# A change to a kernel

A Trainium2 kernel in raw Bass. Each change is traced through the code before it is run; then its result is given, and at the end why.

## The inputs

From the reference program:

~~~python
D_MODEL = 1024
BATCH = 1
SEQ = 1024
DEPTH = 1
DEC_BATCH = 8
DEC_SEQ = 16
PAST_LEN = 1024
CHUNK = 64
GMLP_CHUNK = 128
GMLP_WIDTH = D_MODEL // 2
GMLP_HEADS = 4
GMLP_HEAD_DIM = GMLP_WIDTH // GMLP_HEADS
SSM_WIDTH = D_MODEL - GMLP_WIDTH
SSM_GROUP = 16
SSM_GROUPS = SSM_WIDTH // SSM_GROUP
SSM_STATE = 64
MIX_WIDTH = GMLP_WIDTH + SSM_WIDTH
IN_WIDTH = 2 * GMLP_WIDTH + SSM_WIDTH
N_EXPERTS = 16
N_EXPERT_GROUPS = 4
EXPERTS_PER_GROUP = N_EXPERTS // N_EXPERT_GROUPS
TOP_K = 2
D_EXPERT = D_MODEL // 2
EPS = 1e-6
DT_MIN = 1e-3
DT_MAX = 1e-1
kernel_name = 'hybrid_gmlp_s5_moe_stream_step'
F32 = jnp.float32
~~~

The reference program's inputs, by name, type and shape:

~~~text
x_prompt: float32 [1, 1024, 1024]
x_sample: float32 [8, 16, 1024]
c_prompt: float32 [1, 1024]
c_sample: float32 [8, 1024]
state_s5_re: float32 [1, 8, 32, 64]
state_s5_im: float32 [1, 8, 32, 64]
w_ada: float32 [1, 1024, 6144]
b_ada: float32 [1, 6144]
g_norm_mix: float32 [1, 1024]
g_norm_ffn: float32 [1, 1024]
w_in: float32 [1, 1024, 1536]
gmlp_v_gain: float32 [1, 512]
gmlp_w_spatial: float32 [1, 4, 128, 128]
gmlp_b_spatial: float32 [1, 4, 128]
s5_a_re: float32 [1, 32, 64]
s5_a_im: float32 [1, 32, 64]
s5_log_dt: float32 [1, 32]
s5_b_re: float32 [1, 32, 64, 16]
s5_b_im: float32 [1, 32, 64, 16]
s5_c_re: float32 [1, 32, 16, 64]
s5_c_im: float32 [1, 32, 16, 64]
s5_d: float32 [1, 32, 16]
s5_w_glu: float32 [1, 512, 512]
s5_b_glu: float32 [1, 512]
w_out: float32 [1, 1024, 1024]
w_router: float32 [1024, 16]
b_router: float32 [16]
w_gate: float32 [1, 16, 1024, 512]
w_up: float32 [1, 16, 1024, 512]
w_down: float32 [1, 16, 512, 1024]
g_final: float32 [1024]
~~~

## The kernel

This version passes the check below. Parts that the changes do not touch are left out, as marked.

~~~python
import math
from contextlib import ExitStack
import concourse.bass as bass
from concourse import mybir
ALU = mybir.AluOpType
ACT = mybir.ActivationFunctionType
AX = mybir.AxisListType
F32 = mybir.dt.float32
I32 = mybir.dt.int32
BF16 = mybir.dt.bfloat16
F32R = mybir.dt.float32r
P = 128
D = 1024
KD = D // P
SEQ, DB, DS = 1024, 8, 16
NT = (SEQ + DB * DS) // P
TP = SEQ // P
TOK = NT * P
NC = 1 + DB
GW = D // 2
GH = 4
KG = GW // P
SG, SQ, SS = 32, 16, 64
PR = SG // 2
L = 8
CH = TOK // L
CP = SEQ // L
SB = 2
NE, NG, EG = 16, 4, 4
DE = D // 2
KE = DE // P
BN = 192
HB = BN // 2
CAP = TOK
ROUNDS = CAP // BN
EXTRA = 2 * TOK // (BN + 1)
MAXB = NE + EXTRA
SLOTS, SLW = 2 * KE + KE, D
EPS = 1e-6
PI = math.pi
TWO_PI_HI = 6.28125
TWO_PI_MID = 0.0019340515136718750
TWO_PI_LO = 2 * math.pi - TWO_PI_HI - TWO_PI_MID
assert CAP % BN == 0 and L * SQ == P
def hybrid_step(nc, x_prompt, x_sample, c_prompt, c_sample, state_re, state_im, w_ada, b_ada, g_mix, g_ffn,
# ... lines 46 to 49 left out
    with ctx:
        def sb(name, shape, dt=F32):
            return ctx.enter_context(nc.sbuf_tensor(name, shape, dt))
        def sem(name):
            return ctx.enter_context(nc.semaphore(name))
        ctx.enter_context(nc.allow_non_contiguous_dma(reason="small parameter tables"))
        ub_d = nc.dram_tensor("ub_scratch", (GW, L, CH), F32).ap()
        y_d = nc.dram_tensor("y_scratch", (GW, L, CH), F32).ap()
        h2_d = nc.dram_tensor("h2_scratch", (TOK, D), F32).ap()
        list_d = nc.dram_tensor("list_scratch", (MAXB * BN, 1), I32).ap()
        ys_d = nc.dram_tensor("expert_rows", (MAXB * BN, D), F32).ap()
        sizes = dict(RA=9216, RB=4608, RC=4608, RD=2304, RE=4608, RF=4608, RG=4096, RT=2560, RW=12288)
        arena_at = -(-nc.sbuf_base // 32) * 32
        arena = sb("arena", [P, sum(sizes.values())])
# ... lines 64 to 68 left out
        def area(region, start, *shape, parts=P):
            n = math.prod(shape)
            a = off[region] + start
            flat = arena[0:parts, a:a + n]
            if len(shape) == 1:
                return flat
            names = ["i", "j", "k", "l"][:len(shape)]
            return flat.rearrange("p (" + " ".join(names) + ") -> p " + " ".join(names),
                                  **dict(zip(names[1:], shape[1:])))
        ring = area("RW", 0, 3, KD, 512)
        hT = area("RA", 0, KD, TOK)
        H = area("RA", 0, 2, PR, CH)
        Y = area("RA", 4608, SG, CH)
        dtmp = area("RC", 0, SG, SQ)
        uT = area("RB", 0, KG, TOK)
        vn = area("RC", 0, NT, GW)
        bT = area("RC", 0, KG, TOK)
        ubT = area("RD", 0, 2, L, CH)
        U = area("RE", 0, SG, CH)
        yT = area("RE", 0, KG, L * CH)
        W = area("RF", 0, 2, PR, L + 1, SQ)
        X1 = area("RE", 0, NT, D)
        MT = area("RG", 0, SG, P)
        xin = [area("RT", 0, D), area("RT", D, D), area("RC", 0, D), area("RC", D, D)]
        rows = area("RB", 0, 2, P)
        arow = area("RB", 256, 2, P)
        srow = area("RB", 512, 2, P)
        crow = area("RB", 768, 4, P)
        wsrow = area("RB", 1280, GH, P)
        junk_x = area("RB", 2304, 512).bitcast(BF16)
        junk_h = area("RT", 2048, 512).bitcast(BF16)
        zf = area("RD", 2048, 256)
        vgain = area("RD", 1536, GW)
        bsp = area("RD", 512, GH, P)
        smp = area("RT", 1024, 6, PR, DB)
        cc = area("RT", 2048, 2, PR, SQ)
        arows = area("RD", 1024, 512, parts=NC)
        EH = area("RT", 512, 2, PR, SS)
# ... lines 107 to 110 left out
        KT = area("RE", 0, SG, P, parts=SQ)
# ... lines 112 to 123 left out
        XR = area("RB", 0, 2, D, parts=HB)
        OUT = area("RB", 2048, 2, D, parts=HB)
# ... lines 126 to 129 left out
        def rounded(name, region, start, *shape, dt=F32R):
            return nc.alloc_sbuf_tensor_at(name, [P, *shape], dt, offset=arena_at + 4 * (off[region] + start))
# ... lines 132 to 147 left out
        WO_PIECES = [(0, 0), (0, 2), (0, 4), (0, 6), (1, 4), (1, 6), (1, 0), (1, 2)]
        SLICE_ORDER = [("gate", 0), ("up", 0), ("gate", 1), ("up", 1), ("gate", 2), ("up", 2), ("gate", 3), ("up", 3)] \
            + [("down", f) for f in range(KE)]
        YA = area("RW", 0, 4, 2, D)
# ... lines 152 to 154 left out
        ident = sb("ident", [P, P])
# ... lines 156 to 163 left out
        LP = sb("LP", [P, 2, PR, L + 1])
        LR = sb("LR", [P, 2, PR, L])
# ... lines 166 to 170 left out
        dq = sb("dq", [SQ, SG])
        fs = sb("fs", [P, 2, NC, PR])
        st = sb("st", [P, 6, NT])
# ... lines 174 to 199 left out
        B = [ctx.enter_context(nc.psum_tensor(f"bank{i}", [P, 512], F32)) for i in range(8)]
# ... lines 201 to 212 left out
        S = {n: sem(n) for n in names}
        LDS = [sem(f"ld_slice{n}") for n in range(SLOTS)]
        block = ctx.enter_context(nc.Block())
        def chained(eng, s):
            count = [0]
            def link(ins):
                count[0] += 1
                ins.then_inc(s, 1)
                eng.wait_ge(s, count[0])
            return link
        def cols(w, c):
            return w.rearrange("(k p) n -> p k n", p=P)[:, :, c * 512:(c + 1) * 512]
        ORDER = [("ada", c) for c in range(4)] + [("in", 2), ("in", 1), ("in", 0)] \
            + [("ada", c) for c in range(4, 12)] + [("glu", 0), ("out", 0), ("out", 1)]
        WSRC = {"ada": w_ada[0], "in": w_in[0], "glu": w_glu[0], "out": w_out[0]}
        place = {item: n for n, item in enumerate(ORDER)}
        LDW = [S["ld_w0"], S["ld_w1"], S["ld_w2"]]
        assert [place[item] % 3 for item in (("glu", 0), ("out", 0), ("out", 1), ("in", 1))] == [0, 1, 2, 2]
        def arrived(eng, item):
            n = place[item]
            eng.wait_ge(LDW[n % 3], 16 * (n // 3 + 1))
            return ring[:, n % 3]
        def ada_bank(c):
            return B[(4 if c < 4 else 0) + c % 2]
        x_rows = x_prompt[0].rearrange("(t p) d -> t p d", p=P)
        xs_rows = x_sample.rearrange("b s d -> (b s) d")
        def x_tile(t):
            return x_rows[t] if t < TP else xs_rows
        def c_rows(eng, r, c_in):
            for h in range(2):
                for gg in range(8):
                    src = c_in[0, 16 * h + 2 * gg:16 * h + 2 * gg + 2].rearrange("a q p -> q a p")
                    eng.dma_start(crow[16 * gg:16 * gg + 16, 2 * r + h].rearrange("q (a p) -> q a p", a=2), src).then_inc(S["ld_c"], 16)
        def y_store(eng, pos):
            eng.dma_start(y_d[:, pos].rearrange("(g q) c -> q g c", q=SQ), Y[SQ * pos:SQ * pos + SQ]).then_inc(S["y_out"], 16)
        @block.sync
        def _(sp):
            sp.dma_start(rows[0:8, 0], c_prompt.rearrange("a (k p) -> (a k) p", p=P)).then_inc(S["ld_vec"], 16)
            sp.dma_start(rows[8:72, 0], c_sample.rearrange("a (k p) -> (a k) p", p=P)).then_inc(S["ld_vec"], 16)
            for n in range(3):
                kind, c = ORDER[n]
                sp.dma_start(ring[:, n], cols(WSRC[kind], c)).then_inc(LDW[n], 16)
                if n == 0:
                    sp.dma_start(rows[0:48, 1], b_ada.rearrange("a (k p) -> (a k) p", p=P)).then_inc(S["ld_mlp"], 16)
                    sp.dma_start(rows[48:56, 1], g_mix.rearrange("a (k p) -> (a k) p", p=P)).then_inc(S["ld_mlp"], 16)
                    sp.dma_start(rows[56:64, 1], g_ffn.rearrange("a (k p) -> (a k) p", p=P)).then_inc(S["ld_mlp"], 16)
                    sp.dma_start(rows[64:68, 1], b_glu.rearrange("a (k p) -> (a k) p", p=P)).then_inc(S["ld_mlp"], 16)
            for n in range(3, len(ORDER)):
                if n == place["ada", 5]:
                    sp.wait_ge(S["kt_done"], 1)
                    sp.wait_ge(S["zeroed"], 1)
                    for s in range(L):
                        sp.dma_start(MT[SQ * s:SQ * s + SQ, :, SQ * s:P], KT[:, :, 0:P - SQ * s]).then_inc(S["mt_placed"], 16)
                    sp.wait_ge(S["mt_placed"], 16 * L)
                    sp.wait_ge(S["ub_out0"], 16 * KG // 2)
                    sp.wait_ge(S["ub_out1"], 16 * KG // 2)
                    for s in range(L):
                        sp.dma_start(U[SQ * s:SQ * s + SQ], ub_d[:, s].rearrange("(g q) c -> q g c", q=SQ)).then_inc(S["u_in"], 16)
                kind, c = ORDER[n]
                sp.wait_ge(S["ring_used"], n - 2)
# ... lines 273 to 281 left out
            def slices(e, used):
                for n, (kind, f) in enumerate(SLICE_ORDER):
                    if used is not None:
                        sp.wait_ge(S["w_used"], used + n + 1)
                    if kind == "down":
                        sp.dma_start(w_raw[n], w_down[0, e].rearrange("a (f p) n -> p (a f) n", p=P)[:, f]).then_inc(LDS[n], 16)
                    else:
                        w = w_gate if kind == "gate" else w_up
                        src = w[0, e].rearrange("a (k p) n -> p (a k) n", p=P)[:, :, P * f:P * f + P]
                        sp.dma_start(w_raw[n].rearrange("p (k n) -> p k n", k=KD), src).then_inc(LDS[n], 16)
# ... lines 292 to 309 left out
        def _(gp):
# ... lines 311 to 318 left out
            g.affine_select(out=tri[:, :], in_=tri[:, :], compare_op=ALU.is_gt, fill=0.0, base=0,
                            pattern=[[1, P]], channel_multiplier=-1).then_inc(S["consts"], 1)
            gp.dma_start(arow[0:PR, 0], a_re[0].rearrange("(g a) p -> g (a p)", a=2)).then_inc(S["ld_s5"], 16)
            gp.dma_start(arow[0:PR, 1], a_im[0].rearrange("(g a) p -> g (a p)", a=2)).then_inc(S["ld_s5"], 16)
            for r, (s_in, b_in) in enumerate(((state_re, b_re), (state_im, b_im))):
                gp.dma_start(srow[:, r], s_in[0].rearrange("b (g a) p -> (b g) (a p)", a=2)).then_inc(S["ld_s5"], 16)
                gp.dma_start(bnat[:, r], b_in[0].rearrange("(g a) p q -> (a p) g q", a=2)).then_inc(S["ld_s5"], 16)
            for a in range(2):
                gp.dma_start(q[SS * a:SS * a + SS, 0], log_dt[0].rearrange("(g a) -> a g", a=2)[a].partition_broadcast(SS)).then_inc(S["ld_s5"], 16)
            gp.dma_start(dq[:, :], d_skip[0].rearrange("g q -> q g")).then_inc(S["ld_s5"], 16)
            c_rows(gp, 0, c_re)
            c_rows(gp, 1, c_im)
# ... lines 331 to 338 left out
            for s in range(PR // SB):
                sl = slice(SB * s, SB * s + SB)
                if s == 0:
                    gp.wait_ge(S["xt_ps"], NT)
                    gp.wait_ge(S["e_done"], 1)
                    gp.wait_ge(S["ub_out0"], 16 * KG // 2)
# ... lines 345 to 367 left out
            gp.dma_start(ys_d[NE * BN:MAXB * BN].rearrange("(p a) (b n) -> p (a b) n", p=64, n=256),
                         zf[0:64].unsqueeze(1).to_broadcast([64, EXTRA * BN // 64 * 4, 256])).then_inc(S["ys_zero"], 16)
            gp.wait_ge(S["list_out"], 16)
            gp.wait_ge(S["h2_out0"], 16 * 5)
            gp.wait_ge(S["h2_out1"], 16 * 4)
            def rows_of_block(first):
                gp.dma_start(idx[:, :], list_d[first].rearrange("(h p) a -> p (h a)", p=HB)).then_inc(S["idx_in"], 16)
            def gather_rows():
                for h in range(2):
                    gp.indirect_dma_start(out=XR[:, h], out_offset=None, in_=h2_d,
                                          in_offset=bass.IndirectOffsetOnAxis(ap=idx[:, h:h + 1], axis=0)).then_inc(S["rows_in"], 16)
# ... lines 379 to 396 left out
            def gather_choices(t):
                if t >= 4:
                    gp.wait_ge(S["comb_used"], t - 3)
                for k in range(2):
                    gp.indirect_dma_start(out=YA[:, t % 4, k], out_offset=None, in_=ys_d,
                                          in_offset=bass.IndirectOffsetOnAxis(ap=lst[:, k, t:t + 1], axis=0)).then_inc(S[f"comb_in{t % 4}"], 16)
# ... lines 403 to 410 left out
        @block.scalar
        def _(act):
            a = nc.scalar
            lk = chained(act, S["chain_s"])
            act.dma_start(wsrow, w_sp[0].rearrange("h i j -> i h j")).then_inc(S["ld_mlp"], 16)
            act.dma_start(wr[:, :, :], w_router.rearrange("(k p) n -> p k n", p=P)).then_inc(S["ld_mlp"], 16)
            act.dma_start(brt[:, :], b_router.partition_broadcast(P)).then_inc(S["ld_mlp"], 16)
            def x_sumsq(t):
                act.wait_ge(S[f"ld_x{t % 4}"], 16 * (t // 4 + 1))
                lk(a.activation(junk_x, xin[t % 4], ACT.Square, accum_out=st[:, 0, t:t + 1]))
                a.activation(st[:, 1, t:t + 1], st[:, 0, t:t + 1], ACT.Sqrt, scale=1.0 / D, bias=eps[:, 0:1]).then_inc(S["sq_done"], 1)
            def x_next(t):
                act.wait_ge(S["xt_ps"], t + 1)
                act.dma_start(xin[t % 4], x_tile(t + 4)).then_inc(S[f"ld_x{t % 4}"], 16)
            def modulation_rows(c):
                act.wait_ge(S["ring_used"], place["ada", c] + 1)
                if c:
                    act.wait_ge(S["ada_ps"], c)
                a.copy(arows, ada_bank(c)[0:NC, :]).then_inc(S["ada_rows"], 1)
            act.wait_ge(S["cols_t"], 1)
            a.activation(cT[:, :, :], B[0][:, 128:200].rearrange("p (j k) -> p j k", k=KD), ACT.Silu).then_inc(S["cond_done"], 1)
            for t in range(4):
                act.dma_start(xin[t], x_tile(t)).then_inc(S[f"ld_x{t}"], 16)
            act.wait_ge(S["ws_t"], 1)
            a.copy(wT[:, :, :], B[3][:, :].rearrange("p (h i) -> p h i", h=GH)).then_inc(S["ws_done"], 1)
            act.wait_ge(S["consts"], 3)
            x_sumsq(0)
            x_sumsq(1)
            modulation_rows(0)
            act.wait_ge(S["vec_t"], 1)
            a.copy(vecT[:, :], B[6][:, 0:68]).then_inc(S["cond_done"], 1)
            x_sumsq(2)
            modulation_rows(1)
            x_sumsq(3)
            x_next(0)
            modulation_rows(2)
            x_next(1)
            modulation_rows(3)
            x_sumsq(4)
            act.wait_ge(S["am_done"], 1)
            for t in range(NT):
                act.wait_ge(S["xt_ps"], t + 1)
                if 2 <= t and t + 4 < NT:
                    x_next(t)
                if t < TP:
                    for k in range(4, KD):
                        last = a.activation(hT[:, k, P * t:P * t + P], B[2 * (t % 2) + k // 4][:, P * (k % 4):P * (k % 4) + P],
                                            ACT.Identity, scale=Am[:, k, 0:1], bias=modT[:, k, 0:1])
                    last.then_inc(S["ht_sb_s"], 1)
                if t == 0 or 3 <= t and t + 3 < NT:
                    x_sumsq(5 if t == 0 else t + 3)
            act.wait_ge(S["s5_t"], 1)
            a.copy(aT[:, :, :], B[6][:, 0:32].rearrange("p (r g) -> p r g", r=2)).then_inc(S["cond_t"], 1)
            a.copy(h0[:, :, :, :], B[6][:, 128:384].rearrange("p (r b g) -> p r b g", r=2, b=DB)).then_inc(S["cond_t"], 1)
            a.copy(cc, B[7][:, :].rearrange("p (r g q) -> p r g q", r=2, g=PR)).then_inc(S["cond_t"], 1)
            act.wait_ge(S["ld_s5"], 16 * 9)
            a.activation(q[:, 1], q[:, 0], ACT.Exp).then_inc(S["dt_in"], 1)
            act.wait_ge(S["mg_in"], 1)
            a.activation(q[:, 4], q[:, 2], ACT.Exp).then_inc(S["dt_in"], 1)
            a.activation(q[:, 5], q[:, 2], ACT.Exp, scale=float(L)).then_inc(S["dt_in"], 1)
# ... lines 471 to 473 left out
            def v_weights_high(k):
                a.copy(wv_hi[:, k], wv_raw[:, k]).then_inc(S["wv_hi_done"], 1)
            def v_columns_high(t):
                if t >= 2:
                    act.wait_ge(S["v_ps"], t - 1)
                a.copy(hm_hi[:, t % 2], hT[:, :, P * t:P * t + P]).then_inc(S["hmh_done"], 1)
            for n in range(12):
                j, tb = divmod(n, 3)
                act.wait_ge(S["ub_ps"], n + 1)
                if tb == 0 and j >= 2:
                    act.wait_ge(S[f"ub_out{j % 2}"], 16 * (j // 2))
                a.copy(ubT[:, j % 2, :, 48 * tb:48 * tb + 48],
                       B[4 + n % 4][:, 0:384].rearrange("p (c s) -> p s c", s=L)).then_inc(S["ub_sb"], 1)
                if tb == 2:
                    act.wait_ge(S["ub_sb"], n + 1)
                    act.dma_start(ub_d[P * j:P * j + P], ubT[:, j % 2]).then_inc(S[f"ub_out{j % 2}"], 16)
                if n == 6:
                    act.wait_ge(S["w_table"], 1)
                    arrived(act, ("in", 1))
                if n >= 6:
                    v_weights_high(n - 6)
            v_weights_high(6)
            v_weights_high(7)
            for n in range(SG // 8):
                act.wait_ge(S["kt_ps"], n + 1)
                for o in range(2):
                    last = a.copy(KT[:, 8 * n + o:8 * n + 8:2], B[4 + 2 * (n % 2) + o][0:SQ, :].rearrange("p (g m) -> p g m", g=4))
                last.then_inc(S["kt_sb"], 1)
            act.wait_ge(S["ht_sb_v"], NT)
            v_columns_high(0)
            v_columns_high(1)
            for t in range(NT):
                act.wait_ge(S["v_ps"], t + 1)
                if t + 2 < NT:
                    v_columns_high(t + 2)
                a.activation(vn[:, t], B[4 + (12 + t) % 4][:, :], ACT.Gelu_apprx_tanh).then_inc(S["v_gelu"], 1)
            act.dma_start(vgain, v_gain[0].partition_broadcast(P)).then_inc(S["ld_gain"], 16)
            act.dma_start(bsp, b_sp[0].partition_broadcast(P)).then_inc(S["ld_gain"], 16)
            act.wait_ge(S["stats_v"], NT)
            a.activation(st[:, 2], st[:, 3], ACT.Sqrt, bias=eps[:, 0:1]).then_inc(S["std_v"], 1)
            for n in range(12):
                j, tb = divmod(n, 3)
# ... lines 516 to 555 left out
            def widen(dst, src, first):
                a.copy(dst.rearrange("p (k b s) -> p k b s", k=KD, b=DB),
                       src[:, first:first + KD, 1:NC].unsqueeze(3).to_broadcast([P, KD, DB, DS])).then_inc(S["wide_in"], 1)
            for n, (src, first) in ((1, (Af, 0)), (3, (modT, 24)), (5, (modT, 16))):
                widen(bc[:, n], src, first)
# ... lines 561 to 565 left out
            def wo_high(piece):
                h, k = WO_PIECES[piece]
                a.copy(wo_hi[h][:, k:k + 2], wo_raw[h][:, k:k + 2]).then_inc(S["wo_hi_done"], 1)
            def m_high(t):
                if t >= 2:
                    act.wait_ge(S["wo_ps"], 2 * t - 2)
                a.copy(m_hi[:, t % 2, 0:KG], uT[:, :, P * t:P * t + P])
                a.copy(m_hi[:, t % 2, KG:KD], bT[:, :, P * t:P * t + P]).then_inc(S["mh_done"], 1)
# ... lines 574 to 593 left out
            def h2_columns(t):
                act.wait_ge(S["h2t_ps"], t + 1)
                if t >= 2:
                    act.wait_ge(S["lg_ps"], t - 1)
                for h in range(2):
                    last = a.copy(h2T[:, t % 2, 4 * h:4 * h + 4], B[h][:, :].rearrange("p (k m) -> p k m", k=4))
                last.then_inc(S["h2t_sb"], 1)
                act.dma_start(h2_d[P * t:P * t + P], h2r[:, t % 2]).then_inc(S[f"h2_out{t % 2}"], 16)
            for t in range(NT):
                act.wait_ge(S["x1_done"], t + 1)
                lk(a.activation(junk_h, X1[:, t], ACT.Square, accum_out=st[:, 0, t:t + 1]))
                a.activation(st[:, 1, t:t + 1], st[:, 0, t:t + 1], ACT.Sqrt, scale=1.0 / D, bias=eps[:, 0:1]).then_inc(S["ss_done"], 1)
                if t:
                    h2_columns(t - 1)
# ... lines 608 to 620 left out
            def high_parts(i, *slots):
                for n in slots:
                    act.wait_ge(LDS[n], 16 * i + 16)
                    a.copy(w_hi[n], w_raw[n]).then_inc(S["hi_done"], 1)
# ... lines 625 to 630 left out
            def rows_to_columns(i, h):
                act.wait_ge(S["xt2_ps"], 2 * i + h + 1)
                for m in range(2):
                    last = a.copy(x_hl[:, 4 * m:4 * m + 4, 0, HB * h:HB * h + HB],
                                  B[2 * h + m][:, 0:4 * HB].rearrange("p (k n) -> p k n", k=4))
                last.then_inc(S["xh_done"], 1)
# ... lines 637 to 659 left out
            def first_choice(t):
                act.wait_ge(S[f"comb_in{t % 4}"], 32 * (t // 4) + 32)
                a.activation(YA[:, t % 4, 0], YA[:, t % 4, 0], ACT.Copy, scale=gates[:, 0, t:t + 1]).then_inc(S["comb_scaled"], 1)
            first_choice(0)
            first_choice(1)
            for t in range(NT):
                act.wait_ge(S["fin_ss"], t + 1)
                lk(a.activation(junk_h, X1[:, t], ACT.Square, accum_out=st[:, 0, t:t + 1]))
                a.activation(st[:, 1, t:t + 1], st[:, 0, t:t + 1], ACT.Sqrt, scale=1.0 / D, bias=eps[:, 0:1]).then_inc(S["fin_rs"], 1)
                if t + 2 < NT:
                    first_choice(t + 2)
                act.wait_ge(S["rs_done"], t + 1)
                if t >= 4:
                    act.wait_ge(S[f"y_done{t % 4}"], 16 * (t // 4))
                a.activation(fin[:, t % 4], X1[:, t], ACT.Copy, scale=st[:, 4, t:t + 1]).then_inc(S["fin_scaled"], 1)
        @block.tensor
        def _(pe):
            T = nc.tensor
            pe.wait_ge(S["consts"], 1)
            pe.wait_ge(S["ld_vec"], 16 * 2)
            T.transpose(B[0][:, 128:200], rows[0:72, 0], ident[0:72, 0:72]).then_inc(S["cols_t"], 1)
            pe.wait_ge(S["ld_mlp"], 16 * 7)
            for h in range(GH):
                last = T.transpose(B[3][:, P * h:P * h + P], wsrow[:, h], ident[:, :])
            last.then_inc(S["ws_t"], 1)
            def modulation(c):
                w = arrived(pe, ("ada", c))
                if c >= 2:
                    pe.wait_ge(S["ada_sb"], c - 1)
                for k in range(KD):
                    last = T.matmul(ada_bank(c)[0:NC, :], cT[:, :, k], w[:, k], start=(k == 0), stop=(k == KD - 1))
                last.then_inc(S["ring_used"], 1)
            def modulation_turned(c):
                pe.wait_ge(S["ada_rows"], c + 1)
                for j in range(4):
                    last = T.transpose(ada_bank(c)[:, NC * j:NC * j + NC], arows[:, P * j:P * j + P], ident[0:NC, 0:NC])
                last.then_inc(S["ada_ps"], 1)
            def turned(x, t, banks):
                for k in range(KD):
                    last = T.transpose(B[banks + k // 4][:, P * (k % 4):P * (k % 4) + P], x[:, P * k:P * k + P], ident[:, :])
                return last
            def x_turned(t):
                pe.wait_ge(S["x_norm"], t + 1)
                if t >= 2:
                    pe.wait_ge(S["ht_sb_v"], t - 1)
                    pe.wait_ge(S["ht_sb_s"], t - 1)
                turned(xin[t % 4], t, 2 * (t % 2)).then_inc(S["xt_ps"], 1)
            T.transpose(B[6][:, 0:68], rows[0:68, 1], ident[0:68, 0:68]).then_inc(S["vec_t"], 1)
            pe.wait_ge(S["cond_done"], 1)
            pe.wait_ge(S["ws_done"], 1)
            modulation(0)
            modulation(1)
            modulation_turned(0)
            x_turned(0)
            modulation(2)
            modulation_turned(1)
            x_turned(1)
            modulation(3)
            modulation_turned(2)
            modulation_turned(3)
            for t in range(2, NT):
                x_turned(t)
            pe.wait_ge(S["ld_s5"], 16 * 9)
            pe.wait_ge(S["ld_c"], 16 * 32)
            pe.wait_ge(S["cond_done"], 2)
            for r in range(2):
                T.transpose(B[6][:, PR * r:PR * r + PR], arow[0:PR, r], ident[0:PR, 0:PR])
# ... lines 727 to 733 left out
            for n in range(12):
                j, tb = divmod(n, 3)
                if n < 3:
                    pe.wait_ge(S["ht_sb_v"], 3 * (n + 1))
                    pe.wait_ge(S["ht_sb_s"], min(TP, 3 * (n + 1)))
                if n >= 4:
# ... lines 740 to 748 left out
            for g in range(SG):
                n, gp, lo = g // 8, g // 2, SS * (g % 2)
                if g % 8 == 0 and n >= 2:
                    pe.wait_ge(S["kt_sb"], n - 1)
                for r in range(2):
                    last = T.matmul(B[4 + 2 * (n % 2) + g % 2][0:SQ, P * (gp % 4):P * (gp % 4) + P], bb[lo:lo + SS, r, gp, :],
# ... lines 755 to 757 left out
            pe.wait_ge(S["wv_lo_done"], KD)
            pe.wait_ge(S["kt_sb"], SG // 8)
            for t in range(NT):
                if t >= 4:
# ... lines 762 to 785 left out
            def g_turned(s):
                pe.wait_ge(S["g_nat"], s + 1)
                if s >= 2:
                    pe.wait_ge(S["g_sb"], s - 1)
                for r in range(2):
                    for i in range(SB):
                        last = T.transpose(B[2 + s % 2][:, P * (SB * r + i):P * (SB * r + i) + P],
                                           gnat[:, r, i].rearrange("p l q -> p (l q)"), ident[:, :])
                last.then_inc(S["g_ps"], 1)
# ... lines 795 to 811 left out
            def mix(t):
                if t >= 2:
                    pe.wait_ge(S["mix_sb"], t - 1)
                for h in range(GH):
                    last = T.matmul(B[t % 2][:, P * h:P * h + P], vn[:, t, P * h:P * h + P], (wT if t < TP else wS)[:, h],
                                    start=True, stop=True)
                last.then_inc(S["mix_ps"], 1)
# ... lines 819 to 847 left out
            def spread(n, src, first, own, banks=0):
                if n >= 2:
                    pe.wait_ge(S["bc_sb"], min(n - 1, 6))
                if n % 2:
                    pe.wait_ge(S["wide_in"], n // 2 + 1)
                for k in range(KD):
                    col = src[:, first + k]
                    wide = col[:, 0:1].to_broadcast([P, P]) if n % 2 == 0 else own[:, P * k:P * k + P]
                    last = T.transpose(B[banks + 2 * (n % 2) + k // 4][:, P * (k % 4):P * (k % 4) + P], wide, ident[:, :])
                last.then_inc(S["bc_ps"], 1)
# ... lines 858 to 875 left out
            def h2_turn(t):
                pe.wait_ge(S["h2_rows"], t + 1)
                if t:
                    pe.wait_ge(S["h2t_sb"], t)
                turned(h2r[:, t % 2], t, 0).then_inc(S["h2t_ps"], 1)
            def router(t):
                pe.wait_ge(S["h2t_sb"], t + 1)
                for k in range(KD):
                    last = T.matmul(B[2][:, NE * t:NE * t + NE], h2T[:, t % 2, k], wr[:, k], start=(k == 0), stop=(k == KD - 1))
                last.then_inc(S["lg_ps"], 1)
# ... lines 886 to 934 left out
            def turn_rows(i):
                pe.wait_ge(S["rows_in"], 32 * i + 32)
                for h in range(2):
                    for k in range(KD):
                        last = T.transpose(B[2 * h + k // 4][:, HB * (k % 4):HB * (k % 4) + HB], XR[:, h, P * k:P * k + P],
                                           ident[0:HB, 0:HB])
                    last.then_inc(S["xt2_ps"], 1)
# ... lines 942 to 944 left out
            def products(o, w_h, w_l, k, first, last):
                T.matmul(o[:, 0:2 * BN], w_h, x_hl[:, k].rearrange("p r n -> p (r n)"), start=first, stop=False)
                return T.matmul(o[:, 0:BN], w_l, x_hl[:, k, 0], start=False, stop=last)
            def block_on_pe(i, more):
                pe.wait_ge(S["xt2_sb"], 2 * i + 2)
                for f in range(KE):
                    for m, (bank, name) in enumerate(((f % 2, "gate_ps"), (2 + f % 2, "up_ps"))):
                        n = 2 * f + m
                        pe.wait_ge(S["lo_done"], SLOTS * i + n + 1)
                        if m == 0:
                            pe.wait_ge(S["he_done"], KE * i + (f if f >= 2 else 1))
                        for k in range(KD):
                            last = products(B[bank], w_hi[n][:, P * k:P * k + P], w_lo[n][:, P * k:P * k + P], k, k == 0, k == KD - 1)
# ... lines 958 to 983 left out
        def _(dve):
            v = nc.vector
            lk = chained(dve, S["chain_v"])
            def tt(o, a, b, op):
                return v.tensor_tensor(o, a, b, op)
            dve.wait_ge(S["ws_done"], 1)
            v.memset(wT[64:P, :, 0:64], 0.0).then_inc(S["ws_done"], 1)
            def cmul(o, x, y, t):
                lk(tt(t[0], x[0], y[0], ALU.mult))
                lk(tt(t[1], x[1], y[1], ALU.mult))
                lk(tt(o[0], t[0], t[1], ALU.subtract))
                lk(tt(t[0], x[0], y[1], ALU.mult))
                lk(tt(t[1], x[1], y[0], ALU.mult))
                lk(tt(o[1], t[0], t[1], ALU.add))
            def modulation(c):
                dve.wait_ge(S["ada_ps"], c + 1)
                tt(modT[:, 4 * c:4 * c + 4], ada_bank(c)[:, 0:4 * NC].rearrange("p (j c) -> p j c", j=4),
                   vecT[:, 4 * c:4 * c + 4].unsqueeze(2).to_broadcast([P, 4, NC]), ALU.add).then_inc(S["ada_sb"], 1)
            def x_normalised(t):
                dve.wait_ge(S["sq_done"], t + 1)
                lk(v.reciprocal(st[:, 4, t:t + 1], st[:, 1, t:t + 1]))
                v.tensor_scalar(xin[t % 4], xin[t % 4], st[:, 4, t:t + 1], None, ALU.mult).then_inc(S["x_norm"], 1)
            x_normalised(0)
            x_normalised(1)
            dve.wait_ge(S["cond_done"], 2)
            for c in range(4):
                modulation(c)
                if c < 2:
                    x_normalised(c + 2)
            x_normalised(4)
            dve.wait_ge(S["ada_sb"], 4)
            v.scalar_tensor_tensor(out=Am[:, :, :], in0=modT[:, 8:16], scalar=1.0,
                                   in1=vecT[:, 48:56].unsqueeze(2).to_broadcast([P, KD, NC]),
                                   op0=ALU.add, op1=ALU.mult).then_inc(S["am_done"], 1)
            for t in range(NT):
                dve.wait_ge(S["xt_ps"], t + 1)
                dve.wait_ge(S["am_done"], 1)
                if t < TP:
                    for k in range(4):
                        last = v.tensor_scalar(hT[:, k, P * t:P * t + P], B[2 * (t % 2) + k // 4][:, P * (k % 4):P * (k % 4) + P],
                                               Am[:, k, 0:1], modT[:, k, 0:1], ALU.mult, ALU.add)
                else:
                    for k in range(KD):
                        src = B[2 * (t % 2) + k // 4][:, P * (k % 4):P * (k % 4) + P].rearrange("p (b s) -> p b s", b=DB)
                        o = hT[:, k, P * t:P * t + P].rearrange("p (b s) -> p b s", b=DB)
                        lk(tt(o, src, Am[:, k, 1:NC].unsqueeze(2).to_broadcast([P, DB, DS]), ALU.mult))
                        last = tt(o, o, modT[:, k, 1:NC].unsqueeze(2).to_broadcast([P, DB, DS]), ALU.add)
                last.then_inc(S["ht_sb_v"], 1)
                if t == 0 or 3 <= t and t + 3 < NT:
                    x_normalised(5 if t == 0 else t + 3)
            dve.wait_ge(S["cond_t"], 3)
            dve.wait_ge(S["dt_in"], 1)
            tt(q[:, 2], aT[:, 0], q[:, 1], ALU.mult).then_inc(S["mg_in"], 1)
            lk(tt(q[:, 3], aT[:, 1], q[:, 1], ALU.mult))
            lk(v.tensor_scalar(q[:, 10], q[:, 3], 1.0 / (2 * PI), None, ALU.mult))
            lk(v.tensor_copy(qi[:, :], q[:, 10]))
            lk(v.tensor_copy(q[:, 10], qi[:, :]))
            for part in (TWO_PI_HI, TWO_PI_MID, TWO_PI_LO):
                lk(v.scalar_tensor_tensor(out=q[:, 3], in0=q[:, 10], scalar=-part, in1=q[:, 3], op0=ALU.mult, op1=ALU.add))
            def wrap(x):
                for op, lim, add in ((ALU.is_gt, PI, -2 * PI), (ALU.is_lt, -PI, 2 * PI)):
                    lk(v.tensor_scalar(q[:, 10], x, lim, add, op, ALU.mult))
                    lk(tt(x, x, q[:, 10], ALU.add))
# ... lines 1047 to 1069 left out
            def square(c, s, t0, t1):
                lk(tt(t0, c, c, ALU.mult))
                lk(tt(t1, s, s, ALU.mult))
                lk(v.scalar_tensor_tensor(out=s, in0=s, scalar=2.0, in1=c, op0=ALU.mult, op1=ALU.mult))
                lk(tt(c, t0, t1, ALU.subtract))
                lk(tt(t0, c, c, ALU.mult))
                lk(tt(t1, s, s, ALU.mult))
                lk(tt(t0, t0, t1, ALU.add))
                lk(v.tensor_scalar(t0, t0, -0.5, 1.5, ALU.mult, ALU.add))
                lk(tt(c, c, t0, ALU.mult))
                lk(tt(s, s, t0, ALU.mult))
# ... lines 1081 to 1096 left out
            cmul((bb[:, 0], bb[:, 1]), (bnat[:, 0], bnat[:, 1]), coef,
                 tuple(wtmp2[:, :, r, :] for r in range(2)))
            wide = [P, PR, L + 1, SQ]
            lam = tuple(LP[:, r].unsqueeze(3).to_broadcast(wide) for r in range(2))
            cx = tuple(cc[:, r].unsqueeze(2).to_broadcast(wide) for r in range(2))
            lk(tt(wtmp, lam[0], cx[0], ALU.mult))
            lk(tt(wtmp2, lam[1], cx[1], ALU.mult))
            lk(tt(W[:, 0], wtmp, wtmp2, ALU.subtract))
            lk(tt(wtmp, lam[1], cx[0], ALU.mult))
            lk(tt(wtmp2, lam[0], cx[1], ALU.mult))
            v.scalar_tensor_tensor(out=W[:, 1], in0=wtmp, scalar=-1.0, in1=wtmp2, op0=ALU.mult,
                                   op1=ALU.subtract).then_inc(S["w_table"], 1)
            for k in range(KD):
                dve.wait_ge(S["wv_hi_done"], k + 1)
                tt(wv_lo[:, k], wv_raw[:, k], wv_hi[:, k], ALU.subtract).then_inc(S["wv_lo_done"], 1)
            dve.wait_ge(S["kt_sb"], 4)
            dve.wait_ge(S["ld_s5"], 16 * 9)
            dd = dtmp[0:SQ]
            lk(tt(dd, ident[0:SQ, 0:SQ].unsqueeze(1).to_broadcast([SQ, SG, SQ]), dq[:, :].unsqueeze(2).to_broadcast([SQ, SG, SQ]), ALU.mult))
            tt(KT[:, :, 0:SQ], KT[:, :, 0:SQ], dd, ALU.add).then_inc(S["kt_done"], 1)
            def v_columns_low(t):
                dve.wait_ge(S["hmh_done"], t + 1)
                tt(hm_lo[:, t % 2], hT[:, :, P * t:P * t + P], hm_hi[:, t % 2], ALU.subtract).then_inc(S["hml_done"], 1)
            for r in range(2):
                dve.wait_ge(S[f"ub_out{r}"], 16 * KG // 2)
            v_columns_low(0)
            v_columns_low(1)
            for t in range(NT):
                if t + 2 < NT:
                    v_columns_low(t + 2)
                dve.wait_ge(S["v_gelu"], t + 1)
                lk(v.bn_stats(bn6[:, t % 2], vn[:, t]))
                lk(v.bn_aggr(mv[:, t], bn6[:, t % 2]))
                v.tensor_copy(st[:, 3, t:t + 1], mv[:, t, 1:2]).then_inc(S["stats_v"], 1)
            dve.wait_ge(S["std_v"], 1)
            dve.wait_ge(S["ld_gain"], 32)
            lk(v.reciprocal(st[:, 5], st[:, 2]))
            for t in range(NT):
                lk(v.tensor_scalar(vn[:, t], vn[:, t], mv[:, t, 0:1], st[:, 5, t:t + 1], ALU.subtract, ALU.mult))
                last = tt(vn[:, t], vn[:, t], vgain, ALU.mult)
            last.then_inc(S["v_done"], 1)
            E = tuple(H[:, r, :, 0:P] for r in range(2))
# ... lines 1139 to 1218 left out
            def wo_low(piece):
                h, k = WO_PIECES[piece]
                dve.wait_ge(S["wo_hi_done"], piece + 1)
                tt(wo_lo[h][:, k:k + 2], wo_raw[h][:, k:k + 2], wo_hi[h][:, k:k + 2], ALU.subtract).then_inc(S["wo_lo_done"], 1)
            def m_low(t):
                dve.wait_ge(S["mh_done"], t + 1)
                sl = slice(P * t, P * t + P)
                tt(u_lo[:, :, sl], uT[:, :, sl], m_hi[:, t % 2, 0:KG], ALU.subtract)
                tt(b_lo[:, :, sl], bT[:, :, sl], m_hi[:, t % 2, KG:KD], ALU.subtract).then_inc(S["ml_done"], 1)
# ... lines 1228 to 1265 left out
            def low_parts(i, *slots):
                for n in slots:
                    dve.wait_ge(S["hi_done"], SLOTS * i + n + 1)
                    tt(w_lo[n], w_raw[n], w_hi[n], ALU.subtract).then_inc(S["lo_done"], 1)
# ... lines 1270 to 1284 left out
            def rank(o, x, t, w):
                for i in range(4):
                    lk(v.memset(o[:, :, i], float(i)))
                for d in (1, 2, 3):
                    lk(tt(t[:, :, 0:4 - d], x[:, :, d:4], x[:, :, 0:4 - d], ALU.is_gt))
                    lk(tt(o[:, :, 0:4 - d], o[:, :, 0:4 - d], t[:, :, 0:4 - d], ALU.add))
                    lk(tt(o[:, :, d:4], o[:, :, d:4], t[:, :, 0:4 - d], ALU.subtract))
# ... lines 1292 to 1337 left out
            for c in range(0, 2 * NT, 3):
                tt(at_place[:, c:c + 3], places[:, :].unsqueeze(1).to_broadcast([P, 3, BN]),
                   pos[:, c:c + 3].unsqueeze(2).to_broadcast([P, 3, BN]), ALU.is_equal).then_inc(S["place_done"], 1)
            low_parts(0, 0, 1)
            dve.wait_ge(S["list_ps"], 1)
# ... lines 1343 to 1367 left out
            def both_halves(o, bank):
                return v.tensor_reduce(o, bank[:, 0:2 * BN].rearrange("p (r n) -> p n r", r=2), AX.X, ALU.add)
            def columns_low(i, h):
                dve.wait_ge(S["xh_done"], 2 * i + h + 1)
                for m in range(2):
                    sl = slice(HB * h, HB * h + HB)
                    last = tt(x_hl[:, 4 * m:4 * m + 4, 1, sl], B[2 * h + m][:, 0:4 * HB].rearrange("p (k n) -> p k n", k=4),
                              x_hl[:, 4 * m:4 * m + 4, 0, sl], ALU.subtract)
                last.then_inc(S["xt2_sb"], 1)
# ... lines 1377 to 1419 left out
            def combined(t):
                dve.wait_ge(S["comb_scaled"], t + 1)
                y0, y1 = YA[:, t % 4, 0], YA[:, t % 4, 1]
                lk(v.scalar_tensor_tensor(out=y0, in0=y1, scalar=gates[:, 1, t:t + 1], in1=y0, op0=ALU.mult, op1=ALU.add))
                lk(tt(y0, y0, gfb[:, 0 if t < TP else 1], ALU.mult))
                tt(X1[:, t], X1[:, t], y0, ALU.add).then_inc(S["fin_ss"], 1)
            combined(0)
            for t in range(NT):
# ... lines 1428 to 1431 left out
                dve.wait_ge(S["fin_rs"], t + 1)
                v.reciprocal(st[:, 4, t:t + 1], st[:, 1, t:t + 1]).then_inc(S["rs_done"], 1)
_INS = ['x_prompt', 'x_sample', 'c_prompt', 'c_sample', 'state_s5_re', 'state_s5_im', 'w_ada', 'b_ada', 'g_norm_mix',
        'g_norm_ffn', 'w_in', 'gmlp_v_gain', 'gmlp_w_spatial', 'gmlp_b_spatial', 's5_a_re', 's5_a_im', 's5_log_dt',
        's5_b_re', 's5_b_im', 's5_c_re', 's5_c_im', 's5_d', 's5_w_glu', 's5_b_glu', 'w_out', 'w_router', 'b_router',
        'w_gate', 'w_up', 'w_down', 'g_final']
_OUTS = [(1, SEQ, D), (DB, DS, D), (1, 1, SG, SS), (1, 1, SG, SS), (1, DB, SG, SS), (1, DB, SG, SS), (1, DB, DS, GW)]
def kernel(**inputs):
# ... lines 1440 to 1445 left out
    for name in _INS:
        a = _np.ascontiguousarray(inputs[name])
        arrays[f"in_{name}_dram"] = a
        args.append(nc.dram_tensor(f"in_{name}_dram", a.shape, _mybir.dt.from_np(a.dtype), kind="ExternalInput").ap())
    for i, shape in enumerate(_OUTS):
        args.append(nc.dram_tensor(f"out_{i}_dram", shape, _mybir.dt.float32, kind="ExternalOutput").ap())
# ... lines 1452 to 1455 left out
~~~

## The check

Each version is built for the chip and then run in the instruction-level simulator with its race detector on. The run must end, and the outputs must be finite and agree with the reference within bounds. A version can fail by a data race, a semaphore race, a deadlock, NaN or inf, wrong values, a read of memory that it has not written, or a refusal by the build. The simulator fills memory that was never written with NaN and refuses most reads of bytes that still belong to an earlier tile.

## Change 1, to the kernel above

~~~diff
--- before.py
+++ after.py
@@ -89,7 +89,7 @@
         W = area("RF", 0, 2, PR, L + 1, SQ)
         X1 = area("RE", 0, NT, D)
         MT = area("RG", 0, SG, P)
-        xin = [area("RT", 0, D), area("RT", D, D), area("RC", 0, D), area("RC", D, D)]
+        xin = [area(r, D * n, D) for r, n in (("RT", 0), ("RT", 1), ("RC", 0), ("RC", 1), ("RE", 0), ("RE", 1), ("RE", 2), ("RE", 3))]
         rows = area("RB", 0, 2, P)
         arow = area("RB", 256, 2, P)
         srow = area("RB", 512, 2, P)
@@ -417,11 +417,12 @@
             act.dma_start(brt[:, :], b_router.partition_broadcast(P)).then_inc(S["ld_mlp"], 16)
             def x_sumsq(t):
                 act.wait_ge(S[f"ld_x{t % 4}"], 16 * (t // 4 + 1))
-                lk(a.activation(junk_x, xin[t % 4], ACT.Square, accum_out=st[:, 0, t:t + 1]))
+                lk(a.activation(junk_x, xin[t % 8], ACT.Square, accum_out=st[:, 0, t:t + 1]))
                 a.activation(st[:, 1, t:t + 1], st[:, 0, t:t + 1], ACT.Sqrt, scale=1.0 / D, bias=eps[:, 0:1]).then_inc(S["sq_done"], 1)
-            def x_next(t):
-                act.wait_ge(S["xt_ps"], t + 1)
-                act.dma_start(xin[t % 4], x_tile(t + 4)).then_inc(S[f"ld_x{t % 4}"], 16)
+            def x_load(t):
+                if t >= 8:
+                    act.wait_ge(S["xt_ps"], t - 7)
+                act.dma_start(xin[t % 8], x_tile(t)).then_inc(S[f"ld_x{t % 4}"], 16)
             def modulation_rows(c):
                 act.wait_ge(S["ring_used"], place["ada", c] + 1)
                 if c:
@@ -435,30 +436,32 @@
             a.copy(wT[:, :, :], B[3][:, :].rearrange("p (h i) -> p h i", h=GH)).then_inc(S["ws_done"], 1)
             act.wait_ge(S["consts"], 3)
             x_sumsq(0)
+            x_load(4)
             x_sumsq(1)
+            x_load(5)
             modulation_rows(0)
             act.wait_ge(S["vec_t"], 1)
             a.copy(vecT[:, :], B[6][:, 0:68]).then_inc(S["cond_done"], 1)
             x_sumsq(2)
+            x_load(6)
             modulation_rows(1)
             x_sumsq(3)
-            x_next(0)
+            x_load(7)
+            x_sumsq(4)
             modulation_rows(2)
-            x_next(1)
+            x_sumsq(5)
+            x_load(8)
             modulation_rows(3)
-            x_sumsq(4)
             act.wait_ge(S["am_done"], 1)
             for t in range(NT):
                 act.wait_ge(S["xt_ps"], t + 1)
-                if 2 <= t and t + 4 < NT:
-                    x_next(t)
                 if t < TP:
                     for k in range(4, KD):
                         last = a.activation(hT[:, k, P * t:P * t + P], B[2 * (t % 2) + k // 4][:, P * (k % 4):P * (k % 4) + P],
                                             ACT.Identity, scale=Am[:, k, 0:1], bias=modT[:, k, 0:1])
                     last.then_inc(S["ht_sb_s"], 1)
-                if t == 0 or 3 <= t and t + 3 < NT:
-                    x_sumsq(5 if t == 0 else t + 3)
+                if t + 6 < NT:
+                    x_sumsq(t + 6)
             act.wait_ge(S["s5_t"], 1)
             a.copy(aT[:, :, :], B[6][:, 0:32].rearrange("p (r g) -> p r g", r=2)).then_inc(S["cond_t"], 1)
             a.copy(h0[:, :, :, :], B[6][:, 128:384].rearrange("p (r b g) -> p r b g", r=2, b=DB)).then_inc(S["cond_t"], 1)
@@ -494,14 +497,14 @@
                     v_weights_high(n - 6)
             v_weights_high(6)
             v_weights_high(7)
+            act.wait_ge(S["ht_sb_v"], NT)
+            v_columns_high(0)
+            v_columns_high(1)
             for n in range(SG // 8):
                 act.wait_ge(S["kt_ps"], n + 1)
                 for o in range(2):
                     last = a.copy(KT[:, 8 * n + o:8 * n + 8:2], B[4 + 2 * (n % 2) + o][0:SQ, :].rearrange("p (g m) -> p g m", g=4))
                 last.then_inc(S["kt_sb"], 1)
-            act.wait_ge(S["ht_sb_v"], NT)
-            v_columns_high(0)
-            v_columns_high(1)
             for t in range(NT):
                 act.wait_ge(S["v_ps"], t + 1)
                 if t + 2 < NT:
@@ -678,10 +681,6 @@
             pe.wait_ge(S["consts"], 1)
             pe.wait_ge(S["ld_vec"], 16 * 2)
             T.transpose(B[0][:, 128:200], rows[0:72, 0], ident[0:72, 0:72]).then_inc(S["cols_t"], 1)
-            pe.wait_ge(S["ld_mlp"], 16 * 7)
-            for h in range(GH):
-                last = T.transpose(B[3][:, P * h:P * h + P], wsrow[:, h], ident[:, :])
-            last.then_inc(S["ws_t"], 1)
             def modulation(c):
                 w = arrived(pe, ("ada", c))
                 if c >= 2:
@@ -703,12 +702,16 @@
                 if t >= 2:
                     pe.wait_ge(S["ht_sb_v"], t - 1)
                     pe.wait_ge(S["ht_sb_s"], t - 1)
-                turned(xin[t % 4], t, 2 * (t % 2)).then_inc(S["xt_ps"], 1)
+                turned(xin[t % 8], t, 2 * (t % 2)).then_inc(S["xt_ps"], 1)
+            pe.wait_ge(S["cond_done"], 1)
+            modulation(0)
+            pe.wait_ge(S["ld_mlp"], 16 * 7)
+            for h in range(GH):
+                last = T.transpose(B[3][:, P * h:P * h + P], wsrow[:, h], ident[:, :])
+            last.then_inc(S["ws_t"], 1)
             T.transpose(B[6][:, 0:68], rows[0:68, 1], ident[0:68, 0:68]).then_inc(S["vec_t"], 1)
-            pe.wait_ge(S["cond_done"], 1)
+            modulation(1)
             pe.wait_ge(S["ws_done"], 1)
-            modulation(0)
-            modulation(1)
             modulation_turned(0)
             x_turned(0)
             modulation(2)
@@ -1002,15 +1005,13 @@
             def x_normalised(t):
                 dve.wait_ge(S["sq_done"], t + 1)
                 lk(v.reciprocal(st[:, 4, t:t + 1], st[:, 1, t:t + 1]))
-                v.tensor_scalar(xin[t % 4], xin[t % 4], st[:, 4, t:t + 1], None, ALU.mult).then_inc(S["x_norm"], 1)
+                v.tensor_scalar(xin[t % 8], xin[t % 8], st[:, 4, t:t + 1], None, ALU.mult).then_inc(S["x_norm"], 1)
             x_normalised(0)
             x_normalised(1)
             dve.wait_ge(S["cond_done"], 2)
             for c in range(4):
                 modulation(c)
-                if c < 2:
-                    x_normalised(c + 2)
-            x_normalised(4)
+                x_normalised(c + 2)
             dve.wait_ge(S["ada_sb"], 4)
             v.scalar_tensor_tensor(out=Am[:, :, :], in0=modT[:, 8:16], scalar=1.0,
                                    in1=vecT[:, 48:56].unsqueeze(2).to_broadcast([P, KD, NC]),
@@ -1029,8 +1030,8 @@
                         lk(tt(o, src, Am[:, k, 1:NC].unsqueeze(2).to_broadcast([P, DB, DS]), ALU.mult))
                         last = tt(o, o, modT[:, k, 1:NC].unsqueeze(2).to_broadcast([P, DB, DS]), ALU.add)
                 last.then_inc(S["ht_sb_v"], 1)
-                if t == 0 or 3 <= t and t + 3 < NT:
-                    x_normalised(5 if t == 0 else t + 3)
+                if t + 6 < NT:
+                    x_normalised(t + 6)
             dve.wait_ge(S["cond_t"], 3)
             dve.wait_ge(S["dt_in"], 1)
             tt(q[:, 2], aT[:, 0], q[:, 1], ALU.mult).then_inc(S["mg_in"], 1)
@@ -1109,11 +1110,6 @@
             for k in range(KD):
                 dve.wait_ge(S["wv_hi_done"], k + 1)
                 tt(wv_lo[:, k], wv_raw[:, k], wv_hi[:, k], ALU.subtract).then_inc(S["wv_lo_done"], 1)
-            dve.wait_ge(S["kt_sb"], 4)
-            dve.wait_ge(S["ld_s5"], 16 * 9)
-            dd = dtmp[0:SQ]
-            lk(tt(dd, ident[0:SQ, 0:SQ].unsqueeze(1).to_broadcast([SQ, SG, SQ]), dq[:, :].unsqueeze(2).to_broadcast([SQ, SG, SQ]), ALU.mult))
-            tt(KT[:, :, 0:SQ], KT[:, :, 0:SQ], dd, ALU.add).then_inc(S["kt_done"], 1)
             def v_columns_low(t):
                 dve.wait_ge(S["hmh_done"], t + 1)
                 tt(hm_lo[:, t % 2], hT[:, :, P * t:P * t + P], hm_hi[:, t % 2], ALU.subtract).then_inc(S["hml_done"], 1)
@@ -1121,6 +1117,11 @@
                 dve.wait_ge(S[f"ub_out{r}"], 16 * KG // 2)
             v_columns_low(0)
             v_columns_low(1)
+            dve.wait_ge(S["kt_sb"], 4)
+            dve.wait_ge(S["ld_s5"], 16 * 9)
+            dd = dtmp[0:SQ]
+            lk(tt(dd, ident[0:SQ, 0:SQ].unsqueeze(1).to_broadcast([SQ, SG, SQ]), dq[:, :].unsqueeze(2).to_broadcast([SQ, SG, SQ]), ALU.mult))
+            tt(KT[:, :, 0:SQ], KT[:, :, 0:SQ], dd, ALU.add).then_inc(S["kt_done"], 1)
             for t in range(NT):
                 if t + 2 < NT:
                     v_columns_low(t + 2)
~~~

### Trace

1. The diff, hunk by hunk.
 - `xin` goes from four to eight slots: RT 0 and 1024, RC 0 and 1024, RE 0, 1024, 2048, 3072.
 - ACT: `x_sumsq` reads `xin[t % 8]`; `x_next` becomes `x_load`, with an `xt_ps` wait only for t >= 8. Semaphores `ld_x0..3` stay modulo 4.
 - ACT prologue and tile loop: loads of tiles 4 to 8 come early, and the sums run six tiles ahead.
 - ACT: the `ht_sb_v` wait and `v_columns_high(0)`, `(1)` move ahead of the KT copies.
 - PE: the `wsrow` transposes (bank 3, `ws_t`) and the `vec_t` transpose (bank 6) move behind `modulation(0)`; `ws_done` is awaited after `modulation(1)`.
 - DVE: slots modulo 8, `x_normalised(c + 2)` for all c, and t + 6 in the loop.
 - DVE: the `dd`/`kt_done` group moves from before the `ub_out` waits and `v_columns_low(0)`, `(1)` to after them.

2. Space. RE holds 4608 words, and slot 7 ends at 3072 + 1024 = 4096. The arena does not grow. The printed users of RE are KT, U, yT and X1. KT is written by ACT after `kt_ps`, and PE gets there only after `x_turned(8)`. Other declarations are omitted, so `bnat` and `wtmp` cannot be placed. The printed users close in bounds.

3. Can two DMAs on one `ld_x` semaphore meet the wrong wait? Tile 4 is issued after `x_sumsq(0)`, which waited `ld_x0` >= 16. Tiles 5, 6 and 7 follow `x_sumsq(1)`, `(2)` and `(3)` in the same way. Tile 8 follows `x_sumsq(4)`, which waited `ld_x0` >= 32. Hence one transfer at a time is in flight per semaphore, and the value 16 * (t // 4 + 1) means the full count of the right tile. The Trainium skill's DMA page warns about sharing a semaphore between flights, and that does not occur here.

4. Is slot 0 free when tile 8 lands? `act.wait_ge(S["xt_ps"], t - 7)` gives `xt_ps` >= 1, which follows PE's `x_turned(0)`, itself after `x_norm` >= 1. The read by ACT's `x_sumsq(0)` is behind `sq_done`, which DVE awaited before writing. All former accesses of slot 0 are finished.

5. Does the prologue deadlock?
 - PE needs `cond_done` 1 (ACT, from `cols_t`), runs `modulation(0)`, then ws and vec transposes and `modulation(1)`.
 - ACT gets `ws_t`, copies, raises `ws_done`; DVE starts with its memset and `x_normalised(0)`.
 - ACT `modulation_rows(0)` needs `ring_used` 1, already given, then `vec_t`, already given. PE `modulation_turned(0)` needs `ada_rows` 1, then `x_turned(0)` needs `x_norm` 1.
 - DVE c = 0 takes `ada_ps` 1, then `x_normalised(2)` needs `sq_done` 3; ACT reaches `x_sumsq(2)` right after vecT.
 - PE `modulation(2)` needs `ada_sb` 1. DVE c = 1 needs `ada_ps` 2, then `sq_done` 4 from `x_sumsq(3)`. PE `modulation(3)` needs `ada_sb` 2.
 - ACT's `x_load(8)` needs `xt_ps` 1, and PE's `x_turned(0)` waits on nothing later in ACT.
 - DVE c = 2 needs `sq_done` 5 and c = 3 needs 6; both sums precede `modulation_rows(3)`.
 The chain moves forward at every link.

6. PSUM in the prologue. Bank 3 is written by the ws transposes and read by ACT; `x_turned(0)` writes banks 0 and 1, and `x_turned(1)` banks 2 and 3, all after PE's `ws_done` wait. Bank 6 is separate from the ada banks 4 and 5. Bank 0's conditioning columns are read before `cond_done` 1. Two engines do not meet on one bank there.

7. The tile loop. Sums for t = 0, 1, 2 are tiles 6, 7, 8; with the prologue's 0 to 5 this makes nine `sq_done` increments in tile order. DVE mirrors it: 0, 1, then 2 to 5, then 6, 7, 8. PE's `x_turned(6)` needs `x_norm` 7, which DVE gives in trip 0. Last trips t = 3 to 8 add nothing, and the counts match NT = 9.

8. The moved V columns. DVE's `v_columns_low(0)` needs `hmh_done` 1, and ACT now gives that before the KT copies. Then DVE waits `kt_sb` 4, and ACT's copies need only `kt_ps`. PE waits `wv_lo_done` 8, which DVE produces earlier. No cycle appears. Where `hm_hi` and `hm_lo` lie is omitted, so aliasing with operands of the KT products stays unsettled.

9. What did the old position of the `dd` group protect? `dtmp = area("RC", 0, SG, SQ)` is 32 * 16 = 512 words at RC 0, partitions 0 to 15. `vn = area("RC", 0, NT, GW)` puts `vn[:, 0]` at RC words 0 to 511, all partitions. They are the same bytes. ACT writes `vn[:, 0]` by the Gelu after `act.wait_ge(S["v_ps"], t + 1)` with t = 0.
 Before the change, DVE did `dd`, then the KT addition, then `v_columns_low(0)`, which increments `hml_done`. PE's product for tile 0 consumes `hm_lo[:, 0]`, so `v_ps` 1 lay behind `hml_done` 1 and behind the `dd` chain. `dd`'s write is awaited through `lk`, and its read precedes `v_columns_low` on the in-order DVE.

10. The same trace afterwards. DVE: `v_columns_low(0)` raises `hml_done` to 1, `v_columns_low(1)` to 2, then it waits `kt_sb` 4, writes `dd`, and reads `dd` into KT, raising `kt_done`. PE waits `wv_lo_done` 8 and `kt_sb` 4, both available before `dd` is written, and `hml_done` 1 is available too. It produces `v_ps` 1. ACT then needs `v_ps` 1 only: `v_columns_high(2)` has the same wait, and the Gelu writes RC 0 to 511. Both DVE and PE are released by the same event, `kt_sb` 4, and nothing leads from the `dd` read to the Gelu.

11. Could another path order them? `kt_done` is awaited by SP before the load of `("ada", 5)`, position 8 in ORDER. The V products use `("in", 1)`, position 5, whose split into `wv_hi` and `wv_lo` is already complete. `stats_v` comes from DVE after the group but is awaited by ACT only after all Gelus. `v_gelu` goes from ACT to DVE, the wrong direction. Some lines of PE's V loop are left out; the printed waits supply no `kt_done` edge. In time, the DVE pair may well finish before a tile's matmuls, yet that is timing, not order. The overview page of the Trainium skill states that engines run independently and synchronise only through semaphores.

12. Weighing. The slot widening, loads and prologue reorder hold on the printed lines. The fault met first is the moved `dd` group: DVE's write and read of `dtmp` at RC 0 against ACT's Gelu write of `vn[:, 0]`, unordered once `hml_done` 1 no longer stands behind them. The detector is expected to report a data race; values would probably be right otherwise.

Verdict before the run: it fails with a data race (chance of passing: 8 in 100).

### Result

The version failed with a data race.

~~~text
RaceCondition: Single-core race (core 0)
WRITE(arena) without proper synchronization with prior op READ(arena) which is DVE instruction #198, but this WRITE is only synchronized with DVE instructions through #195.
Prior Instruction I-4355 : DVE TensorTensor wait:S[chain_v]>=129 out=[dt.float32@arena_set+20736:[[48896, 16], [128, 32], [1, 16]]] in=[dt.float32@arena_set+20736:[[48896, 16], [128, 32], [1, 16]], dt.float32@arena_set+13824:[[48896, 16], [1, 512]]] op=AluOpType.add  update:S[kt_done]++1
Current Instruction I-825 : ACT Activation out=[dt.float32@arena_set+13824:[[48896, 128], [1, 512]]] in=[dt.float32@bank4_set:[[512, 128], [1, 512]], 0, 1, 0] func=ActivationFunctionType.Gelu_apprx_tanh  update:S[v_gelu]++1
~~~

## Trying a fix

Steps 9 to 11 found it: DVE #198 is the KT addition reading `dd` at arena 13824 (RC 0), and I-825 is the Gelu writing `vn[:, 0]` there, ordered only through DVE #195, which matches `v_columns_low(0)`. ACT must await `kt_done`; both moved orders stay.

~~~diff
--- before.py
+++ after.py
@@ -506,4 +506,5 @@
                     last = a.copy(KT[:, 8 * n + o:8 * n + 8:2], B[4 + 2 * (n % 2) + o][0:SQ, :].rearrange("p (g m) -> p g m", g=4))
                 last.then_inc(S["kt_sb"], 1)
+            act.wait_ge(S["kt_done"], 1)
             for t in range(NT):
                 act.wait_ge(S["v_ps"], t + 1)
~~~

`kt_done` rises when the addition completes, so the `dd` write and read precede every Gelu. No cycle arises: DVE needs `hmh_done` 2 and `kt_sb` 4, both given by ACT before the new wait, and the other waits are already met. SP's wait on `kt_done` takes nothing away. No count or space changes. The remaining risk is a fault in left-out lines that the first race hid; most of the changed prologue ran before it. Chance of passing: 91 in 100.

The patched version passed the check.

The run confirms that the wait on `kt_done` clears the reported race and that no other fault shows in the simulator; the patched version was not run on a chip. The patch cures the fault and keeps all of the change. It gives up one overlap: `v_columns_high(2)` now also waits for the KT addition. Placing the wait directly before the Gelu of t = 0 would avoid that, untried.

## Why change 1 failed

The rule is that two engines' accesses to the same bytes, at least one of them a write, need a semaphore path between them; the message applies it, and the Trainium skill's overview agrees that engines run in parallel and only semaphores order them. Before the change, `hml_done` 1 came after the `dd` read and likely stood before `v_ps` 1; PE's wait on it is left out. A chip could be harmed: a Gelu write between the write and the read of `dd` would bring its values into KT, and one before the write of `dd` would lose its result in partitions 0 to 15. Timing may hide that.

The trace in hindsight. The trace's verdict of a data race was right. Steps 9 to 11 decided it and hold. Steps 9 and 10 rested on left-out lines of PE's V loop for the use of `hm_lo` and the wait on `hml_done`; the bound "through #195" fits that reading. The patched version adds only the `kt_done` wait, so its pass settles for the simulator the doubts of steps 2 and 8 about unseen RE views and the placing of `hm_hi` and `hm_lo`.

To carry over. When work on a scratch area is moved past an instruction whose semaphore increment starts another engine's chain, check which later accesses by other engines to the same arena bytes were ordered only through that increment: writes, and also reads where the moved work writes.
